# A change to a kernel

A Trainium2 kernel in raw Bass. Each change is traced through the code before it is run; then its result is given, and at the end why.

## The inputs

From the reference program:

~~~python
D_MODEL = 1024
BATCH = 1
SEQ = 512
DEPTH = 2
N_EVEN = (DEPTH + 1) // 2
N_ODD = DEPTH // 2
QBLK = 128
EPS = 1e-6
MASK_VALUE = -1e30
A_WIDTH = D_MODEL // 2
A_HEAD_DIM = 64
A_HEADS = A_WIDTH // (2 * A_HEAD_DIM)
B_WIDTH = D_MODEL - A_WIDTH
POOL_WINDOWS = (2, 4, 8, 16)
B_GROUPS = len(POOL_WINDOWS)
B_GROUP_DIM = B_WIDTH // B_GROUPS
AB_IN = 3 * A_WIDTH + B_WIDTH
C_HEAD_DIM = 64
C_Q_HEADS = D_MODEL // C_HEAD_DIM
C_KV_HEADS = 2
C_GROUP = C_Q_HEADS // C_KV_HEADS
C_WINDOW = 128
C_IN = (C_Q_HEADS + 2 * C_KV_HEADS) * C_HEAD_DIM
D_FF = 2816
CONV_W = 3
DEPTH_2 = 1
HEAD_DIM = 64
SSD_HEADS = 16
SSD_GROUPS = 2
SSD_STATE = 128
SSD_CONV = 4
SSD_CHUNK = 128
SSD_WIDTH = SSD_HEADS * HEAD_DIM
SSD_BC_WIDTH = SSD_GROUPS * SSD_STATE
SSD_XBC_WIDTH = SSD_WIDTH + 2 * SSD_BC_WIDTH
FOX_HEADS = 16
FOX_WIDTH = FOX_HEADS * HEAD_DIM
Q_BLOCK = 128
MIX_WIDTH = SSD_WIDTH + FOX_WIDTH
FFN_CONV = 3
NORM_EPS = 1e-6
Z_END = SSD_WIDTH
XBC_END = Z_END + SSD_XBC_WIDTH
def setup_inputs(seed=0):
    out = dict(first_inputs(seed))
    for name, value in second_inputs(seed + 1).items():
        if name != "x":
            out[name + "_2"] = value
    return out
def setup_inputs(seed=0):
    import zlib
    import numpy as np
    out = dict(_drawn_inputs(seed))
    spreads = {}
    factors = {'a_q_norm': 4.448,
     'a_k_norm': 5.637,
     'a_sub_norm': 4.216,
     'c_norm': 7.07,
     'c_q_norm': 8.0,
     'c_k_norm': 8.0,
     'f_norm': 2.944,
     'f_conv_b': 2.929,
     'norm_mix_w_2': 4.262,
     'ssd_conv_b_2': 21.406,
     'ssd_norm_w_2': 35.686,
     'fox_q_norm_w_2': 32.381,
     'fox_k_norm_w_2': 27.299,
     'norm_ffn_w_2': 17.483,
     'ffn_conv_b_2': 18.109,
     'c_sinks': 8.0,
     'ssd_d_2': 64.0}
    for name, (base, spread) in spreads.items():
        noise = np.random.default_rng([zlib.crc32(name.encode()), seed]).standard_normal(out[name].shape)
        drawn = base * np.exp(spread * noise) if base else spread * noise
        out[name] = jnp.asarray(drawn.astype(out[name].dtype))
    for name, factor in factors.items():
        out[name] = (out[name] * factor).astype(out[name].dtype)
    return out
~~~

## The kernel

This version passes the check below. Parts that the changes do not touch are left out, as marked.

~~~python
from contextlib import ExitStack
import concourse.bass as bass
from concourse import mybir
F32 = mybir.dt.float32
F32R = mybir.dt.float32r
BF16 = mybir.dt.bfloat16
ALU = mybir.AluOpType
ACT = mybir.ActivationFunctionType
P = 128
T = 512
D = 1024
DC = D // P
# ... lines 13 to 19 left out
SLAB = 2048
# ... lines 21 to 46 left out
PHASES = [
# ... lines 48 to 55 left out
FIRST, NSLAB = {}, {}
NS = 0
for _n, _c, _k, _m in PHASES:
    FIRST[_n], NSLAB[_n] = NS, _c
    NS += _c
KM = {_n: (_k, _m) for _n, _c, _k, _m in PHASES}
WOVEN = ("A_MORE", "A_OUT", "C_K", "C_V", "C_Q", "C_O", "S_Z", "X_IN", "S_OUT", "X_OUT")
PLAIN_BEFORE, UNITS_BEFORE = [0], [0]
# ... lines 64 to 67 left out
SLAB_KM = [(_k, _m) for _n, _c, _k, _m in PHASES for _i in range(_c)]
# ... lines 69 to 71 left out
Q1_AHEAD = 24
# ... lines 73 to 91 left out
def woven_slab(s):
    return UNITS_BEFORE[s + 1] > UNITS_BEFORE[s]
def fill_part(s, q, n, ahead=0):
# ... lines 95 to 99 left out
        k, m_n = SLAB_KM[s]
# ... lines 101 to 107 left out
def pairs(eng, n, body, head=0, tail=0):
    for i in range(head):
        body(i)
    if n - head - tail == 1:
        body(head)
    elif n - head - tail > 1:
        with eng.Fori(head, n - tail) as i:
            body(i)
    for i in range(n - tail, n):
        body(i)
def blocks_program(nc, weights, xt, params, consts, scratch, out):
    with ExitStack() as ctx:
        def sem(name):
            return ctx.enter_context(nc.semaphore(name))
        place = [-(-nc.sbuf_base // 32) * 32]
        def at(name, cols, dt=F32, offset=None):
# ... lines 124 to 133 left out
        big = at("big", 24 * T)
        raw = at("raw", 2 * SLAB)
        w_hi, w_lo = at("w_hi", 2 * SLAB, F32R), at("w_lo", 2 * SLAB, F32R)
# ... lines 137 to 140 left out
        token_rs = at("token_rs", T)
# ... lines 142 to 146 left out
        sq = at("sq", 8 * T, offset=mix_at)
        tmp = at("tmp", 8 * T, offset=mix_at + 8 * T * 4)
        scaled_h = at("scaled_h", 4 * T, offset=mix_at + 12 * T * 4)
        att = at("att", 16 * T, offset=mix_at)
# ... lines 151 to 155 left out
        psum = ctx.enter_context(nc.psum_tensor("banks", [P, 8, T], F32))
        def chunk(t, c, lo=0, hi=T):
            return t[:, bass.ds(c * T + lo, hi - lo)]
        def pcol(name, c=0, w=1):
            return par[:, bass.ds(PARAM_AT[name] + c, w)]
# ... lines 161 to 169 left out
        bias = [chunk(att, 6), chunk(att, 7)]
# ... lines 171 to 174 left out
        qg = small[:, 30:33]
# ... lines 176 to 184 stand in the diff
        banks_read = sem("banks_read")
        x_added, sq_done, sq_summed = sem("x_added"), sem("sq_done"), sem("sq_summed")
# ... lines 187 to 189 left out
        silu_done, prod_done, hid_hi_done, hid_lo_done = sem("silu_done"), sem("prod_done"), sem("hid_hi_done"), sem("hid_lo_done")
        act_self, dve_self = sem("act_self"), sem("dve_self")
        setup_done, lam_sum, lam_exp = sem("setup_done"), sem("lam_sum"), sem("lam_exp")
        d_sq, d_stat, d_rs, d_qk = sem("d_sq"), sem("d_stat"), sem("d_rs"), sem("d_qk")
        d_turned_v, d_v = sem("d_turned_v"), sem("d_v")
        d_scored, d_max, d_exp, d_fin = sem("d_scored"), sem("d_max"), sem("d_exp"), sem("d_fin")
        d_pt, d_copied, d_pv, d_out = sem("d_pt"), sem("d_copied"), sem("d_pv"), sem("d_out")
        pooled_done, pool_mm, pool_high, pool_low = sem("pooled_done"), sem("pool_mm"), sem("pool_high"), sem("pool_low")
# ... lines 198 to 200 left out
        x_scaled_in = sem("x_scaled_in")
        x_init, x_taps, x_silu, z_silu = sem("x_init"), sem("x_taps"), sem("x_silu"), sem("z_silu")
        dtf_ready, dtf_exp, cs_ready, cs_stored = sem("dtf_ready"), sem("dtf_exp"), sem("cs_ready"), sem("cs_stored")
# ... lines 204 to 213 left out
        unit_done, unit_read = sem("unit_done"), sem("unit_read")
# ... lines 215 to 230 left out
            def mark(self, ins):
                ins.then_inc(self.s, 1)
                self.n = self.n + 1
            def wait(self):
                self.eng.wait_ge(self.s, self.n)
            def loop(self, n, body, per, head=0, tail=0):
                at = []
                def counted(i):
                    if not (isinstance(i, int) and i < head):
                        if not at:
                            at.append(self.n)
                        self.n = at[0] - head * per + i * per
                    body(i)
                    if isinstance(i, int) and head <= i < n - tail:
                        assert self.n == at[0] + (i + 1 - head) * per, (self.n, per)
                pairs(self.eng, n, counted, head, tail)
                if not tail:
                    self.n = at[0] + (n - head) * per
        run_sum, soft = chunk(att, 0), chunk(att, 1)
# ... lines 250 to 289 left out
            return divmod(t - S_PREP, 4) if S_PREP <= t < S_PREP + 2 * SSD_HEADS else (None, None)
# ... lines 291 to 300 stand in the diff
            return chunk(att, 12 + g % 2)
        def a_width(g):
# ... lines 303 to 308 stand in the diff
            return chunk(big_r, 12 + k)
# ... lines 310 to 324 left out
        def slab_done(eng, s):
            if woven_slab(s):
                eng.wait_ge(unit_done, UNITS_BEFORE[s + 1])
            else:
                eng.wait_ge(mm_done, PLAIN_BEFORE[s + 1])
        def spilled(v):
# ... lines 331 to 344 stand in the diff
            def slab(a, i, cols):
                if not (isinstance(i, int) and a + 2 * i < 2):
                    sp.wait_ge(lo_done, a + 2 * i - 1)
                sp.dma_start(raw[:, (a % 2) * SLAB:(a % 2) * SLAB + cols],
                             weights[bass.ds((a + 2 * i) * P, P), 0:cols]).then_inc(raw_in[a % 2], 16)
# ... lines 350 to 353 left out
                def body(i):
                    slab(a, i, k * m * P)
                    slab(a + 1, i, k * m * P)
# ... lines 357 to 363 left out
            for step in order:
# ... lines 365 to 370 left out
                elif step == "C":
                    for name in ("C_K", "C_V", "C_Q", "C_O"):
                        for s in range(FIRST[name], FIRST[name] + NSLAB[name]):
                            slab(s, 0, slab_columns(s, 0))
                elif step == "S":
                    stream("S_DTF")
                    stream("S_XBC")
                    sp.wait_ge(cs_ready, 1)
                    sp.dma_start(scratch[0:48, :], run_sum[0:48, :]).then_inc(cs_stored, 16)
                    z, xi, so, xo = FIRST["S_Z"], FIRST["X_IN"], FIRST["S_OUT"], FIRST["X_OUT"]
                    def load(s):
                        slab(s, 0, slab_columns(s, 0))
                    def decay_row(h):
# ... lines 384 to 398 left out
                    def cums(it):
                        for m in range(2):
# ... lines 401 to 406 left out
                            elif it == 1:
                                sp.wait_ge(g_scaled, 4)
                            else:
                                sp.wait_ge(f_max, 8 * (it - 1))
                            sp.dma_start(f_bias[it % 2][m], scratch[32 + 2 * it + m:33 + 2 * it + m, :].to_broadcast([P, T])).then_inc(f_cum[it % 2], 16)
                    for s in (z, z + 1, z + 2):
                        load(s)
                    sp.wait_ge(cs_stored, 16)
                    decay_row(0)
                    decay_row(1)
                    for t in range(S_STEPS):
# ... lines 418 to 460 left out
            for q in range(4):
                sp.wait_ge(x_added, last - DC + 2 * q + 2)
                cols = slice(2 * q * T, 2 * (q + 1) * T)
                sp.dma_start(out[:, cols], x[:, cols]).then_inc(stored, 16)
            sp.wait_ge(stored, 4 * 16)
# ... lines 466 to 472 stand in the diff
                        pool.wait_ge(sq_summed, n - 1)
                    pool.tensor_tensor(chunk(sq, 0), chunk(sq, 0), chunk(sq, c), ALU.add).then_inc(sq_summed, 1)
# ... lines 475 to 537 left out
        def _(pe):
            def slab(a, i, k_n, m_n, hi, lo, waits=None, between=None):
                p = a % 2
                s = a + 2 * i
                if not (isinstance(s, int) and s == 0):
                    pe.wait_ge(lo_done, s + 1)
                if not isinstance(s, int):
# ... lines 545 to 552 stand in the diff
                if waits is None:
                    for m in range(m_n):
                        if m and between is not None:
                            between()
                        for k in range(k_n):
                            product(k, m, w_hi, hi, start=(k == 0))
                            product(k, m, w_hi, lo)
                            last = product(k, m, w_lo, hi, stop=(k == k_n - 1))
# ... lines 561 to 567 stand in the diff
                        for m in range(m_n):
# ... lines 569 to 574 left out
            def linear(name, hi, lo, waits, stats=None):
                a, n, (k, m) = FIRST[name], NSLAB[name], KM[name]
                def body(i):
                    slab(a, i, k, m, hi, lo, waits if isinstance(i, int) and i == 0 else None)
                    first = stats is not None and isinstance(i, int) and i == 0
                    if first and a:
                        stat(stats)
                    slab(a + 1, i, k, m, hi, lo, between=(lambda: stat(stats)) if first and a == 0 else None)
                if n > 1:
# ... lines 584 to 589 stand in the diff
            def xh(k):
# ... lines 591 to 596 left out
                return chunk(hid_lo, k)
# ... lines 598 to 614 stand in the diff
# ... lines 615 to 628 left out
                def pool_product(c):
# ... lines 630 to 644 stand in the diff
# ... lines 645 to 695 left out
                for g in range(A_STEPS + 2):
# ... lines 697 to 700 left out
                    if 1 <= g <= A_STEPS:
# ... lines 702 to 709 stand in the diff
# ... lines 710 to 918 left out
            def woven(s, lo, hi, x_hi, x_lo, ready=None):
                k_n, m_n = SLAB_KM[s]
                for n in range(lo, hi):
                    m, k, t = n // (3 * k_n), n // 3 % k_n, n % 3
# ... lines 923 to 930 stand in the diff
                    w, x_part = ((w_hi, x_hi), (w_hi, x_lo), (w_lo, x_hi))[t]
                    ins = pe.matmul(c_bank(u), w[:, at_:at_ + P], x_part(k), start=(k == 0 and t == 0), stop=(k == k_n - 1 and t == 2))
                    if k == k_n - 1 and t == 2:
                        ins.then_inc(unit_done, 1)
# ... lines 935 to 946 stand in the diff
                            product(k, m, w_lo, xh)
# ... lines 948 to 997 left out
                def fill(g):
                    for s, g0, n in C_FILL:
                        if g0 <= g < g0 + n:
# ... lines 1001 to 1003 left out
                            else:
# ... lines 1005 to 1011 stand in the diff
                woven(q, 16, 32, xh, xl)
                pe.wait_ge(unit_read, UNITS_BEFORE[q])
                for j in range(4):
                    last = pe.transpose(psum[:, 2, j * P:(j + 1) * P], chunk(big, 10, j * P, (j + 1) * P), ident)
# ... lines 1016 to 1024 stand in the diff
# ... lines 1025 to 1049 left out
        def _(act):
            me = Self(act, act_self)
            made = set()
            def hi(a, i):
                s = a + 2 * i
                if isinstance(s, int) and (s >= last_slab or s in made):
                    return
                p = a % 2
                act.wait_ge(raw_in[p], 16 * (a // 2 + 1 + i))
                if not isinstance(s, int):
                    act.wait_ge(mm_done, PLAIN_BEFORE[a] + 2 * i - 1)
                elif s >= 2:
                    slab_done(act, s - 2)
                sl = slice(p * SLAB, p * SLAB + slab_columns(a, i))
                act.activation(w_hi[:, sl], raw[:, sl], ACT.Identity).then_inc(hi_done, 1)
# ... lines 1065 to 1068 left out
            def add(name, x_base=None, gain=None):
                a, n, (k, m_n) = FIRST[name], NSLAB[name], KM[name]
                if gain is not None:
                    act.preload_act_table_set("natural_log_exp_and_others")
                def body(i):
                    for j in range(2):
                        hi(a + j + 1, i)
                        if gain is not None:
                            for m in range(m_n):
                                c = (2 * i + j) * m_n + m
                                act.wait_ge(x_added, x_base + c + 1)
                                next_input(c, gain)
                pairs(act, n // 2, body, head=n // 2 if gain is not None else 1, tail=0 if gain is not None else 1)
# ... lines 1082 to 1130 left out
            def a_stage():
# ... lines 1132 to 1144 left out
                def v_copy(it):
                    act.wait_ge(d_turned_v, it + 1)
                    if it >= 2:
                        act.wait_ge(d_pv, 4 * (it - 1))
# ... lines 1149 to 1155 stand in the diff
                        act.wait_ge(d_rs, 6)
# ... lines 1157 to 1176 left out
                def copy(g):
                    w = a_width(g)
                    act.wait_ge(d_pt, g + 1)
                    if g >= 2:
# ... lines 1181 to 1187 stand in the diff
                norm_job(0, 4)
# ... lines 1189 to 1194 left out
                for g in range(A_STEPS + 2):
# ... lines 1196 to 1203 stand in the diff
                        v_copy(g - 8)
# ... lines 1205 to 1229 left out
            def hi_piece(s, q, n):
                sl = slice(s % 2 * SLAB + slab_columns(s, 0) * q // n, s % 2 * SLAB + slab_columns(s, 0) * (q + 1) // n)
                if q == 0:
                    act.wait_ge(raw_in[s % 2], 16 * (s // 2 + 1))
                    slab_done(act, s - 2)
                ins = act.activation(w_hi[:, sl], raw[:, sl], ACT.Identity)
                if q == n - 1:
                    ins.then_inc(hi_done, 1)
            def c_stage():
# ... lines 1239 to 1289 left out
                for n in range(2):
                    if n:
                        hi(o + 4, 0)
                    for c in range(4 * n, 4 * n + 4):
                        act.wait_ge(unit_read, UNITS_BEFORE[o + 2] + c + 1)
# ... lines 1295 to 1315 stand in the diff
                def decays_taken():
# ... lines 1317 to 1351 left out
                for t in range(S_STEPS):
# ... lines 1353 to 1383 left out
                    if n == 3:
# ... lines 1385 to 1391 stand in the diff
                act.wait_ge(f_stat, n + 1)
# ... lines 1393 to 1458 left out
            def gates():
# ... lines 1460 to 1466 left out
                act.activation(a_col[0:48, :], pcol("a_log")[0:48, :], ACT.Exp).then_inc(a_exp, 1)
            act.dma_start(par[:, 0:GAINS_AT], params[:, 0:GAINS_AT]).then_inc(gains_in, 16)
# ... lines 1469 to 1482 stand in the diff
                if step == "A":
# ... lines 1484 to 1492 left out
                else:
                    xb, gain = {"F0": (0, ("c_norm", 0)), "F1": (16, ("mix_norm", 0)), "F2": (32, None)}[step]
                    ffn(step, xb, gain)
# ... lines 1496 to 1504 stand in the diff
                dve.wait_ge(hi_done, s + 1)
                dve.tensor_tensor(w_lo[:, sl], raw[:, sl], w_hi[:, sl].bitcast(F32), ALU.subtract).then_inc(lo_done, 1)
            def next_low(base, c, gain):
                name, g0 = gain
                dve.wait_ge(t_hi, base + c + 1)
                dve.scalar_tensor_tensor(out=chunk(xn_lo, c), in0=chunk(x, c), scalar=pcol(name, g0 + c), in1=chunk(xn_hi, c).bitcast(F32),
                                         op0=ALU.mult, op1=ALU.subtract).then_inc(xn_ready, 1)
            def add(name, base=None, gain=None):
                a, n, (k, m_n) = FIRST[name], NSLAB[name], KM[name]
                def body(i):
                    for j in range(2):
# ... lines 1516 to 1523 left out
                        if gain is not None:
                            for m in range(m_n):
# ... lines 1526 to 1532 stand in the diff
            x_count = [0]
            def ffn_up(name, conv, c_base, n_base, n_rs=None):
                a, n = FIRST[name], NSLAB[name]
                def body(i):
                    for j in range(2):
# ... lines 1538 to 1546 left out
                        for m in range(2):
# ... lines 1548 to 1554 left out
                            me.wait()
# ... lines 1556 to 1563 stand in the diff
                        dve.tensor_tensor(chunk(tmp, m), chunk(tmp, m), chunk(tmp, 2 + m), ALU.mult).then_inc(prod_done, 1)
# ... lines 1565 to 1576 left out
            def a_stage():
# ... lines 1578 to 1636 left out
                def output(it):
                    dve.wait_ge(d_pv, 4 * it + 4)
# ... lines 1639 to 1645 stand in the diff
                    dve.scalar_tensor_tensor(out=chunk(big, h), in0=src, scalar=sub_g, in1=sub_rs,
# ... lines 1647 to 1652 stand in the diff
# ... lines 1653 to 1667 left out
                for g in range(A_STEPS + 2):
                    it = g // 4
                    if 1 <= g <= A_STEPS:
# ... lines 1671 to 1684 stand in the diff
                        for s, m in A_FILL[2][g - 1]:
                            evacuate(s, m)
                    for q in range(2):
                        if g >= q + 1:
                            for s in A_FILL[1][g - q - 1]:
# ... lines 1690 to 1695 stand in the diff
# ... lines 1696 to 1709 left out
            def lo_piece(s, q, n):
                sl = slice(s % 2 * SLAB + slab_columns(s, 0) * q // n, s % 2 * SLAB + slab_columns(s, 0) * (q + 1) // n)
                if q == 0:
                    dve.wait_ge(hi_done, s + 1)
                ins = dve.tensor_tensor(w_lo[:, sl], raw[:, sl], w_hi[:, sl].bitcast(F32), ALU.subtract)
                if q == n - 1:
                    ins.then_inc(lo_done, 1)
            def c_stage():
# ... lines 1718 to 1808 left out
                for n in range(2):
                    if n:
                        lo(o + 4, 0)
                    for m in range(4):
                        evacuate(o + 2 + n, m)
                        if 4 * n + m:
                            next_low(24, 4 * n + m - 1, ("f_norm", DC))
# ... lines 1816 to 1850 stand in the diff
            def gates():
# ... lines 1852 to 1859 left out
                dve.sem_inc(banks_read, 1)
                dve.tensor_scalar(raw_v[r, :], raw_v[r, :], pcol("dtf_bias")[r, :], ccol("sign")[r, :], ALU.add, ALU.mult).then_inc(dtf_ready, 1)
# ... lines 1862 to 1881 stand in the diff
                dve.tensor_tensor_scan(run_sum[r, :], ccol("scan_keep", 0, T)[r, :], diff_u[r, :], 0.0, ALU.mult, ALU.add).then_inc(cs_ready, 1)
            def ssd():
# ... lines 1884 to 1959 left out
                for t in range(S_STEPS):
# ... lines 1961 to 1966 left out
# ... lines 1967 to 1973 stand in the diff
# ... lines 1974 to 2019 left out
                    elif n == 3:
# ... lines 2021 to 2027 stand in the diff
# ... lines 2028 to 2123 left out
            def setup():
# ... lines 2125 to 2131 left out
                dve.tensor_scalar(sub_g, pcol("a_sub"), 1.0 - (0.8 - 0.6), None, ALU.mult)
# ... lines 2133 to 2147 stand in the diff
                elif step == "C":
# ... lines 2149 to 2167 left out
    def linear(w, lo=0, hi=None):
        for c in range(lo, w.shape[1] if hi is None else hi, 256):
            put(w, range(c, c + 256))
# ... lines 2171 to 2189 left out
    k0, k1 = list(range(D, D + 64)), list(range(D + 64, D + 128))
# ... lines 2191 to 2227 left out
        "ssd_conv": taps(a["ssd_conv_w_2"][0]), "ssd_conv_b": cols(a["ssd_conv_b_2"]),
# ... lines 2229 to 2274 left out
    scratch = nc.dram_tensor("scratch", (64 + 24 * P, T), F32, kind="Internal").ap()
# ... lines 2276 to 2280 left out
~~~

## The check

Each version is built for the chip and then run in the instruction-level simulator with its race detector on. The run must end, and the outputs must be finite and agree with the reference within bounds. A version can fail by a data race, a semaphore race, a deadlock, NaN or inf, wrong values, a read of memory that it has not written, or a refusal by the build. The simulator fills memory that was never written with NaN and refuses most reads of bytes that still belong to an earlier tile.

## Change 1, to the kernel above

~~~diff
--- before.py
+++ after.py
@@ -176,9 +176,10 @@
         neg_sink = small[:, 34:50]
         consts_in, masks_in = sem("consts_in"), sem("masks_in")
         gains_in, params_in, late_params_in = sem("gains_in"), sem("params_in"), sem("late_params_in")
-        raw_first, hi_first, lo_first = [sem(f"raw_first{q}") for q in range(3)], sem("hi_first"), sem("lo_first")
+        raw_first, hi_first, lo_first = [sem(f"raw_first{q}") for q in range(4)], sem("hi_first"), sem("lo_first")
         h_scaled = sem("h_scaled")
-        x_in = [sem(f"x_in{q}") for q in range(4)]
+        x_in = [sem(f"x_in{q}") for q in range(5)]
+        sq_second = sem("sq_second")
         raw_in = [sem("raw_in0"), sem("raw_in1")]
         hi_done, lo_done = sem("hi_done"), sem("lo_done")
         mm_done = sem("mm_done")
@@ -291,10 +292,18 @@
         S_STEPS = S_PREP + 2 * SSD_HEADS + S_POST
         def heads64(t):
             return t.rearrange("p j (h o) -> p j h o", o=1).to_broadcast([P, t.shape[1], t.shape[2], 64])
-        def unit_banks(u):
-            return 0 if UNITS_BEFORE[FIRST["C_K"]] <= u < UNITS_BEFORE[FIRST["S_Z"]] else 2
+        def unit_bank(u):
+            low = 0 if UNITS_BEFORE[FIRST["C_K"]] <= u < UNITS_BEFORE[FIRST["S_Z"]] else 2
+            ends = [UNITS_BEFORE[FIRST[n] + 4] for n in ("A_OUT", "C_O", "X_OUT")]
+            if u == UNITS_BEFORE[FIRST["C_V"]]:
+                return 4
+            if any(end - 8 <= u < end and (end - u - 1) % 4 < 2 for end in ends):
+                return 4 + u % 2
+            return low + u % 2
         def c_bank(u):
-            return psum[:, unit_banks(u) + u % 2, :]
+            return psum[:, unit_bank(u), :]
+        def units_of_banks(n, banks):
+            return max([0] + [u + 1 for u in range(n) if unit_bank(u) in banks])
         def a_prob(m, g):
             return chunk(att, 8 + 2 * (g % 2) + m)
         def a_slot(g):
@@ -303,6 +312,8 @@
             return (g % 4 + 1) * P
         def a_unit_chunk(s, m):
             return (2, 6, 10)[s - FIRST["A_MORE"]] + m
+        def pool_bank(c):
+            return 7 if c in (1, 2) else 1
         def a_pool_hi(k):
             return chunk(big_r, 16 + k)
         def a_pool_lo(k):
@@ -331,14 +342,15 @@
             return scratch[64 + v * P:64 + (v + 1) * P, :]
         order = ["A", "F0", "C", "F1", "S", "F2"]
         last_slab = NS
+        FIRST_PIECES = [(0, 1), (1, 2), (2, 4), (4, 6), (6, 8)]
         block = ctx.enter_context(nc.Block())
         @block.sync
         def _(sp):
-            for q in range(4):
-                cols = slice(2 * q * T, 2 * (q + 1) * T)
+            for q, (k0, k1) in enumerate(FIRST_PIECES):
+                cols = slice(k0 * T, k1 * T)
                 sp.dma_start(x[:, cols], xt[:, cols]).then_inc(x_in[q], 16)
-                part = slice(q * SLAB // 4, (q + 1) * SLAB // 4)
-                sp.dma_start(raw[:, part], weights[0:P, part]).then_inc(raw_first[q] if q < 3 else raw_in[0], 16)
+                part = slice(k0 * 2 * P, k1 * 2 * P)
+                sp.dma_start(raw[:, part], weights[0:P, part]).then_inc(raw_first[q] if q < 4 else raw_in[0], 16)
             def late_loads():
                 sp.dma_start(con[:, MASKS_AT:NCON], consts[:, MASKS_AT:NCON]).then_inc(masks_in, 16)
                 sp.dma_start(par[:, LATE_AT:NPAR], params[:, LATE_AT:NPAR]).then_inc(late_params_in, 16)
@@ -466,7 +478,7 @@
         @block.gpsimd
         def _(pool):
             def sum_squares(base):
-                for c in range(1, DC):
+                for c in range(1, DC if base else DC // 2):
                     n = base // DC * (DC - 1) + c
                     pool.wait_ge(sq_done, base + c + 1)
                     if n > 1:
@@ -545,8 +557,8 @@
                     pe.wait_ge(banks_read, PLAIN_BEFORE[a] + 2 * i - 1)
                 elif s >= 2:
                     pe.wait_ge(banks_read, PLAIN_BEFORE[s - 1])
-                    if (woven_slab(s - 1) or woven_slab(s - 2)) and unit_banks(UNITS_BEFORE[s] - 1) == 2 * p:
-                        pe.wait_ge(unit_read, UNITS_BEFORE[s])
+                    if woven_slab(s - 1) or woven_slab(s - 2):
+                        pe.wait_ge(unit_read, units_of_banks(UNITS_BEFORE[s], (2 * p, 2 * p + 1)))
                 def product(k, m, w, x_part, start=False, stop=False):
                     at_ = p * SLAB + (k * m_n + m) * P
                     return pe.matmul(psum[:, 2 * p + m, :], w[:, at_:at_ + P], x_part(k), start=start, stop=stop)
@@ -561,7 +573,7 @@
                 else:
                     for k in range(k_n):
                         if s == 0 and k < 6:
-                            pe.wait_ge(lo_first, k // 2 + 1)
+                            pe.wait_ge(lo_first, k + 1 if k < 2 else k // 2 + 2)
                         elif s == 0:
                             pe.wait_ge(lo_done, 1)
                         pe.wait_ge(waits[0], waits[2] + k + 1)
@@ -584,6 +596,29 @@
                     pairs(pe, n // 2, body, head=1)
                 if n % 2:
                     slab(a + n - 1, 0, k, m, hi, lo)
+            def down(name, hb):
+                a, n, (k_n, m_n) = FIRST[name], NSLAB[name], KM[name]
+                def product(s, k, t, ahead=False):
+                    if ahead:
+                        pe.wait_ge(hid_hi_done if t < 2 else hid_lo_done, hb + k + 1)
+                    w, x_part = ((w_hi, hh), (w_lo, hh), (w_hi, hl))[t]
+                    at_ = s % 2 * SLAB + k * P
+                    return pe.matmul(psum[:, 2 * (s % 2), :], w[:, at_:at_ + P], x_part(k), start=(k == 0 and t == 0), stop=(k == k_n - 1 and t == 2))
+                def body(i):
+                    if not (isinstance(i, int) and i == 0):
+                        slab(a, i, k_n, m_n, hh, hl)
+                        slab(a + 1, i, k_n, m_n, hh, hl)
+                        return
+                    for s, k0, k1 in ((a, 0, k_n - 2), (a + 1, 0, 4), (a, k_n - 2, k_n), (a + 1, 4, k_n)):
+                        if k0 == 0:
+                            pe.wait_ge(lo_done, s + 1)
+                            pe.wait_ge(banks_read, PLAIN_BEFORE[s - 1])
+                        for k in range(k0, k1):
+                            for t in range(3):
+                                last = product(s, k, t, s == a)
+                        if k1 == k_n:
+                            last.then_inc(mm_done, 1)
+                pairs(pe, n // 2, body, head=1)
             def stat(base):
                 pe.wait_ge(sq_summed, (base // DC + 1) * (DC - 1))
                 pe.matmul(psum[:, 7, :], ones, chunk(sq, 0), start=True, stop=True).then_inc(stat_done, 1)
@@ -598,17 +633,19 @@
             def ffn(f, xn_base, stats):
                 linear(f"{f}_U0", xh, xl, (t_hi, xn_ready, xn_base), stats)
                 hb = {"F0": 0, "F1": 22, "F2": 44}[f]
-                linear(f"{f}_D0", hh, hl, (hid_hi_done, hid_lo_done, hb))
+                down(f"{f}_D0", hb)
                 linear(f"{f}_U1", xh, xl, None)
-                linear(f"{f}_D1", hh, hl, (hid_hi_done, hid_lo_done, hb + 12))
+                down(f"{f}_D1", hb + 12)
             def a_stage():
                 def norm_job(n, bank):
                     it, which = n // 2, n % 2
                     pe.wait_ge(d_sq, n + 1)
                     if n == 2:
                         pe.wait_ge(banks_read, NSLAB["A_IN"])
-                    elif n in (4, 6):
-                        pe.wait_ge(pool_low, n - 2)
+                    elif n == 4:
+                        pe.wait_ge(pool_low, 1)
+                    elif n == 6:
+                        pe.wait_ge(pool_low, 4)
                     elif n:
                         pe.wait_ge(d_rs, n)
                     pe.matmul(psum[:, bank, :], pair_ones, (sq_q, sq_k)[which], start=True, stop=True).then_inc(d_stat, 1)
@@ -630,15 +667,17 @@
                     pe.wait_ge(pooled_done, c + 1)
                     if c == 0:
                         pe.wait_ge(late_params_in, 16)
-                    if c % 2:
-                        pe.wait_ge(pool_low, c)
+                    if c in (0, 3):
+                        pe.wait_ge(d_rs, 4 if c == 0 else 6)
+                    elif c == 1:
+                        pe.wait_ge(d_v, 2)
                     else:
-                        pe.wait_ge(d_rs, c + 4)
-                    pe.matmul(psum[:, 1, :], pcol("w_group", c * P, P), chunk(big, 16 + c), start=True, stop=True).then_inc(pool_mm, 1)
+                        pe.wait_ge(pool_low, 2)
+                    pe.matmul(psum[:, pool_bank(c), :], pcol("w_group", c * P, P), chunk(big, 16 + c), start=True, stop=True).then_inc(pool_mm, 1)
                 def squares_summed(h):
                     pe.wait_ge(sub_sq, h + 1)
                     if h == 0:
-                        pe.wait_ge(d_v, 2)
+                        pe.wait_ge(pool_low, 3)
                     elif h == 1:
                         pe.wait_ge(d_v, 4)
                     else:
@@ -702,8 +741,8 @@
                         turn(g - 1)
                     if g % 4 < 2 and it + 1 < A_HEADS:
                         norm_job(2 * (it + 1) + g % 4, 1)
-                    elif g % 4 >= 2 and it < 2:
-                        pool_product(2 * it + g % 4 - 2)
+                    if g in (2, 3, 5, 6):
+                        pool_product((2, 3, 5, 6).index(g))
                     if g == 1:
                         turn_v(1)
                     elif g in (9, 10):
@@ -923,8 +962,8 @@
                     u = UNITS_BEFORE[s] + m
                     if n == lo:
                         pe.wait_ge(lo_done, s + 1)
-                    if k == 0 and t == 0 and u >= 2:
-                        pe.wait_ge(unit_read, u - 1)
+                    if k == 0 and t == 0 and units_of_banks(u, (unit_bank(u),)):
+                        pe.wait_ge(unit_read, units_of_banks(u, (unit_bank(u),)))
                     if m == 0 and t == 0 and ready is not None:
                         ready(k)
                     at_ = s % 2 * SLAB + (k * m_n + m) * P
@@ -935,12 +974,14 @@
             def c_stage():
                 def first_slab(s):
                     pe.wait_ge(lo_done, s + 1)
-                    pe.wait_ge(banks_read, PLAIN_BEFORE[s])
+                    pe.wait_ge(banks_read, PLAIN_BEFORE[s - 1])
                     u = UNITS_BEFORE[s]
                     def product(k, m, w, x_part, start=False, stop=False):
                         at_ = s % 2 * SLAB + (2 * k + m) * P
                         return pe.matmul(c_bank(u + m), w[:, at_:at_ + P], x_part(k), start=start, stop=stop)
                     for k in range(DC):
+                        if k == 5:
+                            stat(16)
                         pe.wait_ge(t_hi, 16 + k + 1)
                         for m in range(2):
                             product(k, m, w_hi, xh, start=(k == 0))
@@ -1005,7 +1046,6 @@
                                 woven(s, lo, hi, c_hi_chunk, c_lo_chunk, out_ready(0))
                 q, o = FIRST["C_Q"], FIRST["C_O"]
                 first_slab(FIRST["C_K"])
-                stat(16)
                 woven(FIRST["C_V"], 0, 24, xh, xl)
                 woven(q, 0, 16, xh, xl)
                 norm_job(0)
@@ -1016,9 +1056,8 @@
                 last.then_inc(c_turned_v, 1)
                 norm_job(1)
                 woven(q, 32, 48, xh, xl)
-                woven(q + 1, 0, 12, xh, xl)
                 norm_job(2)
-                woven(q + 1, 12, Q1_AHEAD, xh, xl)
+                woven(q + 1, 0, Q1_AHEAD, xh, xl)
                 for g in range(C_STEPS + 2):
                     if g < C_STEPS:
                         scores(g)
@@ -1149,7 +1188,7 @@
                     act.activation(vtok[it % 2], psum[:, 7, :], ACT.Identity).then_inc(d_v, 1)
                 def pooled_high(c):
                     act.wait_ge(pool_mm, c + 1)
-                    act.activation(a_pool_hi(c), psum[:, 1, :], ACT.Identity, scale=pcol("b_scale", c)).then_inc(pool_high, 1)
+                    act.activation(a_pool_hi(c), psum[:, pool_bank(c), :], ACT.Identity, scale=pcol("b_scale", c)).then_inc(pool_high, 1)
                 def sub_norm(h):
                     act.wait_ge(sub_stat, h + 1)
                     if h == 0:
@@ -1181,7 +1220,6 @@
                         act.wait_ge(d_pv, g - 1)
                     act.activation(a_slot(g)[:, 0:w], psum[:, 6, 0:w], ACT.Identity).then_inc(d_copied, 1)
                 o = FIRST["A_OUT"]
-                hi(1, 0)
                 token_norm()
                 hi(2, 0)
                 hi(3, 0)
@@ -1196,8 +1234,8 @@
                     it = g // 4
                     if g % 4 in (1, 2) and it + 1 < A_HEADS:
                         norm_job(2 * (it + 1) + g % 4 - 1, 1)
-                    elif g in (3, 4, 7, 8):
-                        pooled_high(2 * ((g - 3) // 4) + (g - 3) % 4)
+                    if g in (3, 4, 6, 7):
+                        pooled_high((3, 4, 6, 7).index(g))
                     if g == 2:
                         v_copy(1)
                     elif g in (10, 11):
@@ -1295,21 +1333,19 @@
                         next_input(c, ("f_norm", DC))
             def xbc():
                 a = FIRST["S_XBC"]
-                def body(i):
-                    for j in range(2):
-                        if not (isinstance(i, int) and i == 0 and j == 0):
-                            hi(a + j + 1, i)
-                        for t in (2 * j, 2 * j + 1):
-                            c = 4 * i + t
-                            act.wait_ge(x_scaled_in, c + 1)
-                            if not (isinstance(i, int) and i == 0):
-                                act.wait_ge(x_silu, c - 3)
-                            act.activation(chunk(tmp, t), chunk(att, 4 + t), ACT.Identity,
-                                           bias=pcol("ssd_conv_b", c), scale=pcol("ssd_conv", 4 * c + 3)).then_inc(x_init, 1)
-                        for t in (2 * j, 2 * j + 1):
-                            act.wait_ge(x_taps, 4 * i + t + 1)
-                            act.activation(chunk(big, 4 * i + t), chunk(tmp, t), ACT.Silu).then_inc(x_silu, 1)
-                pairs(act, 3, body, head=1)
+                for n in range(NSLAB["S_XBC"]):
+                    for m in range(2):
+                        c, t = 2 * n + m, 2 * (n % 2) + m
+                        act.wait_ge(x_scaled_in, c + 1)
+                        if n >= 2:
+                            act.wait_ge(x_silu, c - 3)
+                        act.activation(chunk(tmp, t), chunk(att, 4 + t), ACT.Identity,
+                                       bias=pcol("ssd_conv_b", c), scale=pcol("ssd_conv", 4 * c + 3)).then_inc(x_init, 1)
+                    hi(a + n + 2, 0)
+                    for m in range(2):
+                        c, t = 2 * n + m, 2 * (n % 2) + m
+                        act.wait_ge(x_taps, c + 1)
+                        act.activation(chunk(big, c), chunk(tmp, t), ACT.Silu).then_inc(x_silu, 1)
             def ssd():
                 z = FIRST["S_Z"]
                 act.preload_act_table_set("natural_log_exp_and_others")
@@ -1385,7 +1421,8 @@
                         x_v_copy(0)
                         group_norm(1)
                     for s in S_FILL[1][t]:
-                        hi_piece(s + 1, 0, 1)
+                        if s > z:
+                            hi_piece(s + 1, 0, 1)
                 for c in range(4, DC):
                     gated_high(c)
             def x_norm_job(n):
@@ -1469,14 +1506,16 @@
             act.dma_start(con[:, 0:MASKS_AT], consts[:, 0:MASKS_AT]).then_inc(consts_in, 16)
             act.preload_act_table_set("natural_log_exp_and_others")
             act.wait_ge(gains_in, 16)
-            for q in range(4):
+            for q, (k0, k1) in enumerate(FIRST_PIECES):
                 act.wait_ge(x_in[q], 16)
-                for c in (2 * q, 2 * q + 1):
+                for c in range(k0, k1):
                     act.activation(chunk(xn_hi, c), chunk(x, c), ACT.Identity, scale=pcol("ab_norm", c)).then_inc(t_hi, 1)
-                part = slice(q * SLAB // 4, (q + 1) * SLAB // 4)
-                act.wait_ge(raw_first[q] if q < 3 else raw_in[0], 16)
-                act.activation(w_hi[:, part], raw[:, part], ACT.Identity).then_inc(hi_first if q < 3 else hi_done, 1)
+                part = slice(k0 * 2 * P, k1 * 2 * P)
+                act.wait_ge(raw_first[q] if q < 4 else raw_in[0], 16)
+                act.activation(w_hi[:, part], raw[:, part], ACT.Identity).then_inc(hi_first if q < 4 else hi_done, 1)
             for c in range(DC):
+                if c == 3:
+                    hi(1, 0)
                 act.activation(chunk(sq, c), chunk(x, c), ACT.Square).then_inc(sq_done, 1)
             act.wait_ge(consts_in, 16)
             for step in order:
@@ -1496,9 +1535,10 @@
         @block.vector
         def _(dve):
             me = Self(dve, dve_self)
+            split_ahead = set()
             def lo(a, i):
                 s = a + 2 * i
-                if isinstance(s, int) and s >= last_slab:
+                if isinstance(s, int) and (s >= last_slab or s in split_ahead):
                     return
                 p = a % 2
                 sl = slice(p * SLAB, p * SLAB + slab_columns(a, i))
@@ -1526,7 +1566,7 @@
                                 c = (2 * i + j) * m_n + m
                                 if c:
                                     next_low(base, c - 1, gain)
-                pairs(dve, n // 2, body, head=n // 2 if gain is not None else 0, tail=0 if gain is not None else 1)
+                pairs(dve, n // 2, body, head=n // 2 if gain is not None else 1, tail=0 if gain is not None else 1)
                 if gain is not None:
                     next_low(base, DC - 1, gain)
                 x_count[0] += n * m_n
@@ -1556,8 +1596,9 @@
                             dve.scalar_tensor_tensor(
                                 out=chunk(tmp, t, 2), in0=bank[:, 0:T - 2], scalar=pcol(conv, 3 * c),
                                 in1=chunk(tmp, t, 2), op0=ALU.mult, op1=ALU.add).then_inc(conv_done, 1)
-                    if not (isinstance(i, int) and i == n // 2 - 1):
-                        lo(a + 3, i)
+                    lo(a + 3, i)
+                    if isinstance(i, int) and i == n // 2 - 1:
+                        split_ahead.add(a + 3 + 2 * i)
                     dve.wait_ge(conv_done, 2 * n_base + 4 * i + 4)
                     for m in range(2):
                         dve.wait_ge(silu_done, n_base + 2 * i + m + 1)
@@ -1639,7 +1680,7 @@
                     dve.tensor_copy(chunk(big, it), psum[:, 0, :]).then_inc(d_out, 1)
                 def pooled_low(c):
                     dve.wait_ge(pool_high, c + 1)
-                    dve.scalar_tensor_tensor(out=a_pool_lo(c), in0=psum[:, 1, :], scalar=pcol("b_scale", c), in1=a_pool_hi(c).bitcast(F32),
+                    dve.scalar_tensor_tensor(out=a_pool_lo(c), in0=psum[:, pool_bank(c), :], scalar=pcol("b_scale", c), in1=a_pool_hi(c).bitcast(F32),
                                              op0=ALU.mult, op1=ALU.subtract).then_inc(pool_low, 1)
                 def sub_scale(h, src):
                     dve.wait_ge(sub_done, h + 1)
@@ -1647,6 +1688,14 @@
                                              op0=ALU.mult, op1=ALU.mult).then_inc(sub_scaled, 1)
                 o = FIRST["A_OUT"]
                 lo(1, 0)
+                for c in range(DC // 2 + 1, DC):
+                    dve.wait_ge(sq_done, c + 1)
+                    if c > DC // 2 + 1:
+                        dve.wait_ge(sq_second, c - DC // 2 - 1)
+                    dve.tensor_tensor(chunk(sq, DC // 2), chunk(sq, DC // 2), chunk(sq, c), ALU.add).then_inc(sq_second, 1)
+                dve.wait_ge(sq_second, DC // 2 - 1)
+                dve.wait_ge(sq_summed, DC // 2 - 1)
+                dve.tensor_tensor(chunk(sq, 0), chunk(sq, 0), chunk(sq, DC // 2), ALU.add).then_inc(sq_summed, DC // 2)
                 dve.wait_ge(rs_ready, 1)
                 evacuated(0, 0)
                 lo(2, 0)
@@ -1671,14 +1720,12 @@
                         finish(g - 1)
                     if g < A_STEPS:
                         maxima(g)
-                    if g < 2:
-                        pool_group(2 + g)
                     if g % 4 == 2 and it:
                         output(it - 1)
                     if g % 4 in (1, 2) and it + 1 < A_HEADS:
                         scaled(2 * (it + 1) + g % 4 - 1)
-                    elif g in (3, 4, 7, 8):
-                        pooled_low(2 * ((g - 3) // 4) + (g - 3) % 4)
+                    if g in (3, 4, 6, 7):
+                        pooled_low((3, 4, 6, 7).index(g))
                     if g % 4 == 0 and it >= 2:
                         sub_scale(it - 2, chunk(big, it - 2))
                     if g:
@@ -1690,6 +1737,8 @@
                                 lo_piece(s + 1, q, 2)
                     if g % 4 == 2 and it + 1 < A_HEADS:
                         alibi(it + 1)
+                    if g in (0, 4):
+                        pool_group(2 + g // 4)
                 for t in range(A_STEPS + 1, A_STEPS + 4):
                     if t == A_STEPS + 3:
                         dve.wait_ge(d_pv, A_STEPS)
@@ -1816,35 +1865,39 @@
                 next_low(24, DC - 1, ("f_norm", DC))
             def xbc():
                 a = FIRST["S_XBC"]
-                def body(i):
-                    for j in range(2):
-                        if not (isinstance(i, int) and i == 0 and j == 0):
-                            lo(a + j + 1, i)
-                        dve.wait_ge(mm_done, PLAIN_BEFORE[a + j] + 2 * i + 1)
-                        for t in (2 * j, 2 * j + 1):
-                            dve.tensor_tensor(chunk(att, 4 + t), psum[:, 2 * ((a + j) % 2) + t % 2, :], token_rs[:, :], ALU.mult).then_inc(x_scaled_in, 1)
-                        dve.wait_ge(x_scaled_in, 4 * i + 2 * j + 2)
-                        dve.sem_inc(banks_read, 1)
-                        for t in (2 * j, 2 * j + 1):
-                            c = 4 * i + t
-                            bank = chunk(att, 4 + t)
-                            dve.wait_ge(x_init, c + 1)
-                            for back in (1, 2, 3):
-                                ins = dve.scalar_tensor_tensor(
-                                    out=chunk(tmp, t, back), in0=bank[:, 0:T - back], scalar=pcol("ssd_conv", 4 * c + 3 - back),
-                                    in1=chunk(tmp, t, back), op0=ALU.mult, op1=ALU.add)
-                                if back < 3:
-                                    me.mark(ins)
-                                    me.wait()
-                                else:
-                                    ins.then_inc(x_taps, 1)
-                        if 2 * i + j == 0:
-                            softplus_s()
-                        elif 2 * i + j == 1:
-                            softplus_series()
-                        elif 2 * i + j == 2:
-                            softplus_end()
-                me.loop(3, body, 8, head=2, tail=1)
+                for n in range(NSLAB["S_XBC"]):
+                    dve.wait_ge(mm_done, PLAIN_BEFORE[a + n + 1])
+                    for m in range(2):
+                        dve.tensor_tensor(chunk(att, 4 + 2 * (n % 2) + m), psum[:, 2 * ((a + n) % 2) + m, :], token_rs[:, :], ALU.mult).then_inc(x_scaled_in, 1)
+                    dve.wait_ge(x_scaled_in, 2 * n + 2)
+                    dve.sem_inc(banks_read, 1)
+                    for m in range(2):
+                        c, t = 2 * n + m, 2 * (n % 2) + m
+                        bank = chunk(att, 4 + t)
+                        dve.wait_ge(x_init, c + 1)
+                        for back in (1, 2, 3):
+                            ins = dve.scalar_tensor_tensor(
+                                out=chunk(tmp, t, back), in0=bank[:, 0:T - back], scalar=pcol("ssd_conv", 4 * c + 3 - back),
+                                in1=chunk(tmp, t, back), op0=ALU.mult, op1=ALU.add)
+                            if back < 3:
+                                me.mark(ins)
+                                me.wait()
+                            else:
+                                ins.then_inc(x_taps, 1)
+                        if m == 0:
+                            lo(a + n + 2, 0)
+                    if n == 0:
+                        softplus_ratio()
+                    elif n == 1:
+                        softplus_square()
+                        softplus_terms((13,))
+                    elif n == 2:
+                        softplus_terms((11, 9, 7))
+                    elif n == 3:
+                        softplus_terms((5, 3))
+                        softplus_sum()
+                    elif n == 4:
+                        running_sums()
             def in_turn(ins):
                 me.mark(ins)
                 me.wait()
@@ -1862,20 +1915,22 @@
                 lo(a + 2, 0)
             r = slice(0, 48)
             s_u, s_sq, poly = one_u[r, :], diff_u[r, :], ln_v[r, :]
-            def softplus_s():
+            def softplus_ratio():
                 dve.wait_ge(dtf_exp, 1)
                 in_turn(dve.tensor_scalar(poly, u_exp[r, :], 2.0, None, ALU.add))
                 in_turn(dve.reciprocal(poly, poly))
+            def softplus_square():
                 in_turn(dve.tensor_tensor(s_u, u_exp[r, :], poly, ALU.mult))
                 in_turn(dve.tensor_tensor(s_sq, s_u, s_u, ALU.mult))
-            def softplus_series():
                 in_turn(dve.tensor_scalar(poly, s_sq, 1.0 / 15, None, ALU.mult))
-                for n in (13, 11, 9, 7, 5, 3):
+            def softplus_terms(orders):
+                for n in orders:
                     in_turn(dve.scalar_tensor_tensor(out=poly, in0=poly, scalar=1.0 / n, in1=s_sq, op0=ALU.add, op1=ALU.mult))
-            def softplus_end():
+            def softplus_sum():
                 in_turn(dve.scalar_tensor_tensor(out=poly, in0=poly, scalar=1.0, in1=s_u, op0=ALU.add, op1=ALU.mult))
                 in_turn(dve.tensor_scalar(raw_v[r, :], raw_v[r, :], 0.0, None, ALU.max))
                 in_turn(dve.scalar_tensor_tensor(out=soft[r, :], in0=poly, scalar=2.0, in1=raw_v[r, :], op0=ALU.mult, op1=ALU.add))
+            def running_sums():
                 dve.wait_ge(a_exp, 1)
                 in_turn(dve.tensor_scalar(a_col[r, :], a_col[r, :], ccol("sign")[r, :], -1.0, ALU.mult, ALU.mult))
                 in_turn(dve.tensor_scalar(diff_u[r, :], soft[r, :], a_col[r, :], None, ALU.mult))
@@ -1967,7 +2022,8 @@
                     n = t - S_PREP - 2 * SSD_HEADS
                     if t:
                         for s in S_FILL[1][t - 1]:
-                            lo_piece(s + 1, 0, 2)
+                            if s > z:
+                                lo_piece(s + 1, 0, 2)
                     if t == 1:
                         ends_taken()
                     elif 2 <= t < 10:
@@ -2021,7 +2077,8 @@
                         x_scaled(1)
                     if t:
                         for s in S_FILL[1][t - 1]:
-                            lo_piece(s + 1, 1, 2)
+                            if s > z:
+                                lo_piece(s + 1, 1, 2)
                 for c in range(4, DC):
                     scaled(c)
             def x_scaled(n):
@@ -2133,15 +2190,15 @@
                 dve.tensor_scalar(neg_sink, pcol("sinks", 0, 16), -1.0, None, ALU.mult).then_inc(setup_done, 1)
                 dve.wait_ge(setup_done, 1)
             dve.wait_ge(gains_in, 16)
-            for q in range(4):
-                part = slice(q * SLAB // 4, (q + 1) * SLAB // 4)
-                if q < 3:
+            for q, (k0, k1) in enumerate(FIRST_PIECES):
+                part = slice(k0 * 2 * P, k1 * 2 * P)
+                if q < 4:
                     dve.wait_ge(hi_first, q + 1)
                 else:
                     dve.wait_ge(hi_done, 1)
-                dve.tensor_tensor(w_lo[:, part], raw[:, part], w_hi[:, part].bitcast(F32), ALU.subtract).then_inc(lo_first if q < 3 else lo_done, 1)
-                next_low(0, 2 * q, ("ab_norm", 0))
-                next_low(0, 2 * q + 1, ("ab_norm", 0))
+                dve.tensor_tensor(w_lo[:, part], raw[:, part], w_hi[:, part].bitcast(F32), ALU.subtract).then_inc(lo_first if q < 4 else lo_done, 1)
+                for c in range(k0, k1):
+                    next_low(0, c, ("ab_norm", 0))
             for step in order:
                 if step == "A":
                     a_stage()
~~~

### Trace

1. Inventory, in diff order.
   - Semaphores: `raw_first` grows to 4 and `x_in` to 5; `sq_second` is new.
   - `unit_bank` sends some units to banks 4 and 5; `units_of_banks` and `pool_bank` are new.
   - SP: the first loads are cut by `FIRST_PIECES`.
   - GpSimd: the first sum of squares stops at chunk 3.
   - PE: `slab` unit waits, `lo_first` waits, new `down`, changed waits in `norm_job`, `pool_product` and `squares_summed`, `first_slab` with `banks_read` one lower and `stat(16)` inside.
   - ACT: pool banks, `hi(1, 0)` moved, `xbc` rewritten with `hi(a + n + 2, 0)`, `hi_piece` skipped for s == z, first pieces.
   - DVE: `split_ahead`, `ffn_up`, second half of the squares, pool order, `xbc` rewritten with `lo(a + n + 2, 0)`, softplus cut into five parts with `running_sums()` at n == 4, `lo_piece` skipped for s == z, first pieces.

2. First pieces. Columns are `k0*256` to `k1*256`: 0, 256, 512, 1024, 1536, 2048, so all of the slab is covered. PE's waits: k=0 on `lo_first` 1, k=1 on 2, k=2,3 on 3, k=4,5 on 4, k=6,7 on `lo_done` 1. DVE increments `lo_first` four times in that piece order. Every product reads a piece already split.

3. Sum of squares, base 0. GpSimd adds chunks 1 to 3, taking `sq_summed` to 3. DVE adds 5, 6, 7 into chunk 4; its first wait, `sq_done` 6, covers chunk 4 too. It waits for `sq_second` 3 and `sq_summed` 3, then adds 4, giving 7, which is what `stat(0)` awaits. For base 8, n = 8 waits for 7. The Trainium skill names 1 as the compute increment; this increment of 4 is a residual doubt about the build, with no printed check refusing it.

4. `hi(1, 0)` inside the squares loop: does it cycle? SP loads slab 1 with no `lo_done` wait since s < 2, and ACT increments `hi_done` to 2 only after slab 0's increment. `lo(1, 0)` still comes before DVE's squares, so nothing circles.

5. `down`, first trip: slab a runs k 0 to k_n-3 with hidden waits, then a+1 runs k 0 to 3, whose hidden chunks were already awaited; then the rest of each. `mm_done` still rises in the order a, a+1. The two accumulation groups lie in banks `2*(s%2)`, 0 and 2, so neither `start` clears the other's bits. `split_ahead` keeps `add` from splitting slab a+1 again, and `head=1` makes that trip an integer.

6. Units. Four consecutive units at an end take two low banks and banks 4 and 5, with distinct parities. `woven` waits for the last earlier unit in the same bank, and `slab` for the last in its two banks. Moving C_V to bank 4 leaves the first C_Q unit waiting on C_K's unit in its bank. `first_slab` waits one `banks_read` less; with C_K at an even slab, the unread F0_D1 slab is in bank 2, while C_K writes 0 and 1. The tables fixing that parity are left out, but the U and D counts (12, 8, 10, 8) and the A slabs are even. `stat(16)` writes bank 7 amid groups in banks 0 and 1, a separate zero region.

7. A pool products: c = 1, 2 go to bank 7 after `d_v` 2 and `pool_low` 2; c = 0, 3 to bank 1 after `d_rs` 4 and 6. `squares_summed(0)` waits for `pool_low` 3, the last bank 7 pool read. ACT and DVE use the same `pool_bank(c)`. The surrounding A loops are partly left out.

8. `xbc`, slab numbers. Old code had three trips of two slabs, so S_XBC has six: a to a+5. The next slab is z = FIRST["S_Z"] = a+6; the new skip `if s > z` for the split of z+1 agrees, since n = 5 now splits a+7 = z+1. On DVE the old `lo(a + j + 1, i)` split z at n = 5; the new `lo(a + n + 2, 0)` splits it at n = 4, inside `if m == 0`.

9. Who loads z, and when? SP runs `stream("S_XBC")`, then `sp.wait_ge(cs_ready, 1)`, then the scratch store, and only after that `for s in (z, z + 1, z + 2): load(s)`. So z's `raw_in` increment cannot come before `cs_ready` reaches 1.

10. Who raises `cs_ready`? The printed increment is on the `tensor_tensor_scan` into `run_sum`, the end of the softplus chain. The old `softplus_end()` ran after n = 2, three trips before `lo` of z. The new `running_sums()` runs after the m loop of n = 4, behind the `lo` in that trip.

11. By hand. n = 0 to 3 split a+2 to a+5, all from `stream("S_XBC")`; each `hi` waits only for slab a+n to be multiplied, so these go through. At n = 4, ACT issues the two `x_init` activations, then `hi(a + 6, 0)`, which waits for z's load on `raw_in[z % 2]`. DVE finishes m = 0's taps, then `lo(a + 6, 0)` waits for `hi_done` z+1. That needs ACT; ACT needs SP's load of z; SP stands at `cs_ready` 1; and `cs_ready` needs DVE to pass this wait and reach `running_sums()`.

12. Can anything open the circle? ACT's earlier `x_init` for both m is already issued and does not help. The `stream` interior is partly left out, but its body loads `slab(a, i, ...)` and `slab(a + 1, i, ...)` of the named phase, and z has its own `load`; loading it in both would count `raw_in` twice. DVE's queue is strict FIFO, so `running_sums()` cannot overtake the wait.

13. Remaining: `hi(z+1)` at n = 5 and the `s > z` skips match each other in index, but are never reached. The race questions left open in steps 6 and 7 rest on unseen lines and show no definite fault. Forecast: DVE, ACT and SP stop in the S stage at n = 4 on every schedule, a deadlock over the load of S_Z's first slab.

Verdict before the run: it deadlocks (chance of passing: 4 in 100).

### Result

The version deadlocked.

~~~text
DeadlockException: Deadlock detected!
simulate(): machine quiescent with 30 timeline(s) still parked — deadlock:
  core 0 I-13409: parked on SemWait { wait: SyncWait { sync_type: semaphore, id: 120, ant_name: Some("hi_done"), wait_mode: sem_ge_imm, wait_value: Some(106), wait_reg: None }, receive_overhead_ns: 7 }
  core 0 I-417: parked on SemWait { wait: SyncWait { sync_type: semaphore, id: 176, ant_name: Some("cs_ready"), wait_mode: sem_ge_imm, wait_value: Some(1), wait_reg: None }, receive_overhead_ns: 0 }
  core 0 I-5031: parked on SemWait { wait: SyncWait { sync_type: semaphore, id: 176, ant_name: Some("cs_ready"), wait_mode: sem_ge_imm, wait_value: Some(1), wait_reg: None }, receive_overhead_ns: 29 }
[cut]
~~~

## Trying a fix

Steps 9 to 11 found it. `hi_done` 106 is the wait of `lo(a + n + 2, 0)` on slab 105, the first of S_Z; `cs_ready` 1 is what SP awaits before loading it. One repair is to raise `cs_ready` before that split, so `running_sums()` moves to n == 3, after `softplus_sum()`.

~~~diff
--- before.py
+++ after.py
@@ -1897,5 +1897,4 @@
                         softplus_terms((5, 3))
                         softplus_sum()
-                    elif n == 4:
                         running_sums()
             def in_turn(ins):
~~~

At n == 3 the vector engine depends on no S_Z load, and `soft` has just been computed, so `cs_ready` rises and SP can load both slabs split at n == 4 and 5. The operations and their order within the softplus chain stay as they were. The main risk is a second fault later in the S stage or in F2, which the deadlock hid: the skipped pieces for s == z, or the units in banks 4 and 5, whose neighbours are partly unseen. Chance of passing: 80 in 100.

The patched version passed the check.

The pass confirms that raising `cs_ready` before the split of z breaks the circle; the patched version was not run on a chip. It is a cure that gives up one part of the change: the softplus work ends at n == 3, so n == 4 has none. By the printed order, calling `running_sums()` at n == 4 ahead of the tap loop should also serve; it was not run. The try states as a fact that slab 105 is the first of S_Z; that number rests on the left-out `PHASES`. SP's wait for `cs_ready` stands in the printed code, though the message names no engine.

## Why change 1 failed

The rule comes from the code: each queue keeps program order, so a wait must not stand ahead of the work that its own producer needs. Before the change, `softplus_end()` at n = 2 ended in the scan and z was split at n = 5, which kept `cs_ready` ahead of z's split. A chip would hang too, since the Trainium skill's page on debugging hangs lists unsatisfiable semaphore waits as a cause; not run there.

The trace in hindsight. The forecast was right. Steps 9 to 11 decided it.

One false phrase, in step 11: "each `hi` waits only for slab a+n to be multiplied". `hi` also has `act.wait_ge(raw_in[p], ...)`, which the step itself uses one sentence later.

Step 6's counts "(12, 8, 10, 8)" rest on the left-out `PHASES`. Step 7 rests partly on left-out loops, and step 12 on the partly unseen `stream`. Step 3's doubt about the increment of 4 is settled for build and simulator: the patched version keeps it and passed.

To carry over. When a split or load is moved earlier on one queue, find the DMA that feeds it and every wait ahead of that DMA on its issuing queue, then check that none needs work now placed after the moved step.
